# A change to a kernel

A Trainium2 kernel in Tile. Each change is traced through the code before it is run; then its result is given, and at the end why.

## The inputs

From the reference program:

~~~python
D_MODEL = 1024
BATCH = 1
SEQ = 512
DEPTH = 1
SB_HEADS = 16
SB_HEAD_DIM = 64
SB_WIDTH = SB_HEADS * SB_HEAD_DIM
RET_HEADS = 4
RET_QK_DIM = 256
RET_V_DIM = 2 * RET_QK_DIM
RET_QK_WIDTH = RET_HEADS * RET_QK_DIM
RET_V_WIDTH = RET_HEADS * RET_V_DIM
N_BRANCH = 2
BLOCK = 128
D_FF = -(-8 * D_MODEL // (3 * 256)) * 256
ROPE_BASE = 10000.0
EPS = 1e-6
N_MOD = 6
IN_SPLITS = (SB_WIDTH, 2 * SB_WIDTH, 3 * SB_WIDTH,
             3 * SB_WIDTH + RET_QK_WIDTH,
             3 * SB_WIDTH + 2 * RET_QK_WIDTH,
             3 * SB_WIDTH + 2 * RET_QK_WIDTH + RET_V_WIDTH,
             3 * SB_WIDTH + 2 * RET_QK_WIDTH + 2 * RET_V_WIDTH)
IN_WIDTH = 3 * SB_WIDTH + 2 * RET_QK_WIDTH + 2 * RET_V_WIDTH + N_BRANCH * D_MODEL
kernel_name = 'hybrid_stickbreaking_retention_block'
_drawn_inputs = setup_inputs
def setup_inputs(seed: int = 0) -> dict:
    key = jax.random.key(seed)
    ks = jax.random.split(key, 14)
    def nrm(k, shape, fan_in):
        return jax.random.normal(k, shape, jnp.float32) * (fan_in ** -0.5)
    x = jax.random.normal(ks[0], (BATCH, SEQ, D_MODEL), jnp.float32)
    c = jax.random.normal(ks[1], (BATCH, D_MODEL), jnp.float32)
    w_ada = nrm(ks[2], (DEPTH, D_MODEL, N_MOD * D_MODEL), D_MODEL)
    b_ada = 0.02 * jax.random.normal(ks[3], (DEPTH, N_MOD * D_MODEL), jnp.float32)
    g_norm1 = 1.0 + 0.02 * jax.random.normal(ks[4], (DEPTH, D_MODEL), jnp.float32)
    w_in = nrm(ks[5], (DEPTH, D_MODEL, IN_WIDTH), D_MODEL)
    b_branch = 0.02 * jax.random.normal(ks[6], (DEPTH, N_BRANCH * D_MODEL), jnp.float32)
    w_proj_sb = nrm(ks[7], (DEPTH, SB_WIDTH, D_MODEL), SB_WIDTH)
    w_proj_ret = nrm(ks[8], (DEPTH, RET_V_WIDTH, D_MODEL), RET_V_WIDTH)
    w_out = nrm(ks[9], (DEPTH, D_MODEL, D_MODEL), D_MODEL)
    g_norm2 = 1.0 + 0.02 * jax.random.normal(ks[10], (DEPTH, D_MODEL), jnp.float32)
    w_ffn_in = nrm(ks[11], (DEPTH, D_MODEL, 2 * D_FF), D_MODEL)
    w_ffn_out = nrm(ks[12], (DEPTH, D_FF, D_MODEL), D_FF)
    g_final = 1.0 + 0.02 * jax.random.normal(ks[13], (D_MODEL,), jnp.float32)
    return {'x': x, 'c': c, 'w_ada': w_ada, 'b_ada': b_ada, 'g_norm1': g_norm1,
            'w_in': w_in, 'b_branch': b_branch, 'w_proj_sb': w_proj_sb,
            'w_proj_ret': w_proj_ret, 'w_out': w_out, 'g_norm2': g_norm2,
            'w_ffn_in': w_ffn_in, 'w_ffn_out': w_ffn_out, 'g_final': g_final}
def setup_inputs(seed=0):
    import zlib
    import numpy as np
    out = dict(_drawn_inputs(seed))
    spreads = {}
    factors = {'g_norm1': 4.474, 'b_branch': 8.0, 'g_norm2': 4.448, 'g_final': 2.784}
    for name, (base, spread) in spreads.items():
        noise = np.random.default_rng([zlib.crc32(name.encode()), seed]).standard_normal(out[name].shape)
        drawn = base * np.exp(spread * noise) if base else spread * noise
        out[name] = jnp.asarray(drawn.astype(out[name].dtype))
    for name, factor in factors.items():
        out[name] = (out[name] * factor).astype(out[name].dtype)
    return out
~~~

## The kernel

This version passes the check below. Parts that the changes do not touch are left out, as marked.

~~~python
from contextlib import ExitStack
import numpy as np
import concourse.bacc as _bacc
import concourse.bass as bass
import concourse.tile as tile
from concourse import mybir
from concourse._compat import with_exitstack
from concourse.bass_utils import run_bass_kernel_spmd
F32 = mybir.dt.float32
F32R = mybir.dt.float32r
I32 = mybir.dt.int32
AF = mybir.ActivationFunctionType
ALU = mybir.AluOpType
PSUM = bass.MemoryType.PSUM
DRAM = bass.MemoryType.DRAM
P = 128
D = 1024
S = 512
KT = D // P
SBH = 16
HD = 64
RH = 4
RK = 256
RV = 512
DFF = 2816
NF = DFF // P
EPS = 1e-6
WCOLS = 1024
C_Q, C_K, C_V = 0, 1024, 2048
C_RQ, C_RK, C_RV, C_RG, C_BR = 3072, 4096, 5120, 7168, 9216
PE_SHIFT = (0,)
FF_CHUNKS = ((0, 1), (1, 2), (3, 2), (5, 2), (7, 2), (9, 2))
def weight_plan():
    plan = []
    def add(key, src, r0, nk, cols):
        plan.append((key, src, r0, nk, cols))
    def rng(a, n):
        return [(a, n)]
# ... lines 39 to 76 left out
BUFS = dict(raw=3, araw=2, whi=4, wlo=4, h=8, q=8, v=4, s=8, qp=2, o=8, t=7, ps=4, z=3, av=1, sm=12)
PLAN = weight_plan()
WIDX = {e[0]: n for n, e in enumerate(PLAN)}
ADA = (
# ... lines 81 to 86 left out
GEO = ((0, 0, 0, 512), (1, 0, 128, 384), (2, 0, 256, 256), (2, 256, 384, 128))
SEG = ((0, 1, 384, 896), (1, 2, 0, 0), (2, 1, 0, 512), (3, 0, 0, 0))
TGEO = ((0, 0), (1, 0), (2, 0), (1, 384))
TBANKW = (512, 512, 256)
# ... lines 91 to 100 left out
):
    nc = tc.nc
    cpool = ctx.enter_context(tc.tile_pool(name="cpool", bufs=1))
    wpool = ctx.enter_context(tc.tile_pool(name="wpool", bufs=1))
    apool = ctx.enter_context(tc.tile_pool(name="apool", bufs=1))
    pspool = ctx.enter_context(tc.tile_pool(name="pspool", bufs=8, space=PSUM))
    dpool = ctx.enter_context(tc.tile_pool(name="dpool", bufs=1, space=DRAM))
    uid = [0]
    def nm(s):
        uid[0] += 1
        return f"{s}_{uid[0]}"
    def ps():
        return pspool.tile([P, S], F32, tag="ps", bufs=BUFS["ps"], name=nm("ps"))
    def psa():
        return pspool.tile([P, S], F32, tag="av", bufs=BUFS["av"], name=nm("av"))
    def psz():
        return pspool.tile([P, S], F32, tag="z", bufs=BUFS["z"], name=nm("z"))
    def pair(tag):
        return apool.tile([P, 2, S], F32R, tag=tag, bufs=BUFS[tag], name=nm(tag))
    def tmp():
        return apool.tile([P, S], F32, tag="t", bufs=BUFS["t"], name=nm("t"))
    def otile():
        return apool.tile([P, S], F32, tag="o", bufs=BUFS["o"], name=nm("o"))
    def small(n, dt=F32):
        return cpool.tile([P, n], dt, tag=f"sm{n}{dt}", bufs=BUFS["sm"], name=nm("sm"))
    def f(ap):
        return ap.bitcast(F32)
    NCON = P + 48
    con = cpool.tile([P, NCON], F32, name="con")
    def table(src):
        t = wpool.tile([P, WCOLS], F32, tag="wlo", bufs=BUFS["wlo"], name=nm("table"))
        nc.sync.dma_start(t[:, : src.shape[1]], src)
        return t
    sm = cpool.tile([P, SM_N], F32, name="sm")
    cact = wpool.tile([P, D], F32, tag="whi", bufs=BUFS["whi"], name="cact")
    nc.sync.dma_start(sm, smalls)
    xpairs = [apool.tile([P, 2 * S], F32, tag="q", bufs=BUFS["q"], name=nm("x")) for _ in range(KT // 2)]
# ... lines 138 to 144 left out
    ones = cpool.tile([P, P], F32, name="ones")
    nc.vector.memset(ones, 1.0)
    eps = cpool.tile([P, 1], F32, name="eps")
    nc.vector.memset(eps, EPS)
    shifts = cpool.tile([P, KT], F32, name="shifts")
# ... lines 150 to 152 left out
    mod = cpool.tile([P, 48], F32, name="mod")
    ccol, g1b = mod[:, 0:KT], mod[:, KT : 2 * KT]
    negones = cpool.tile([P, P], F32R, name="negones")
    nc.vector.tensor_scalar_mul(negones, ones, -1.0)
    def load_raw(src, n, tag="raw"):
        raw = wpool.tile([P, WCOLS], F32, tag=tag, bufs=BUFS[tag], name=nm(tag))
        nc.sync.dma_start(raw[:, :n], src[:, :n])
        return raw
    def split(dst_hi, dst_lo, src, scale=1.0, eng=None):
        nc.scalar.activation(dst_hi, src, AF.Copy, scale=scale)
        if isinstance(scale, float) and scale == 1.0:
            return (eng or nc.vector).tensor_sub(dst_lo, src, f(dst_hi))
        return nc.vector.scalar_tensor_tensor(
            dst_lo, src, scale, f(dst_hi), op0=ALU.mult, op1=ALU.subtract
        )
    last_low = [None]
    due = []
    def weight(key, adding=False):
        idx = WIDX[key]
        _, _, _, nk, cols = PLAN[idx]
        nc_cols = sum(n for _, n in cols)
        n = nk * nc_cols
        raw = load_raw(wp[idx], n)
        hi = wpool.tile([P, WCOLS], F32R, tag="whi", bufs=BUFS["whi"], name=nm("whi"))
        lo = wpool.tile([P, WCOLS], F32R, tag="wlo", bufs=BUFS["wlo"], name=nm("wlo"))
        if adding:
            nc.scalar.activation(hi[:, :n], raw[:, :n], AF.Copy)
            low_dma(wp[idx][:, :n], hi[:, :n], lo[:, :n])
        else:
            last_low[0] = split(hi[:, :n], lo[:, :n], raw[:, :n])
        v = lambda t: t[:, :n].rearrange("p (k c) -> p k c", k=nk)
        return v(hi), v(lo)
    def mm(o, lhs, rhs, start, stop):
        return nc.tensor.matmul(o, lhs, rhs, start=start, stop=stop, skip_group_check=True).ins
    def mm3(o, lh, ll, rh, rl, start, stop):
        mm(o, lh, rh, start, False)
        mm(o, lh, rl, False, False)
        mm(o, ll, rh, False, stop)
    def gemm(o, w, acts, start=True, stop=True, t0=0, t1=S, ks=None):
        hi, lo = w
        n = len(acts)
        for k in ks or range(n):
            a = acts[k]
            ah, al = a if isinstance(a, tuple) else (a[:, 0, :], a[:, 1, :])
            mm3(o, hi[:, k, :], lo[:, k, :], ah[:, t0:t1], al[:, t0:t1],
                start and k == 0, stop and k == n - 1)
            if k == 2 and due:
                due.pop()()
    def ada_raw(n, tag):
        raws = []
        for half in range(2):
            raw = (apool if tag == "s" else wpool).tile([P, D], F32, tag=tag, bufs=BUFS[tag], name=nm(tag))
            nc.sync.dma_start(raw, wada[2 * n + half])
            raws.append(raw)
        return raws
    def ada(n, raws):
        pair_cols = []
        for raw, c in zip(raws, ADA[n]):
            col = small(1)
            nc.vector.scalar_tensor_tensor(
                raw, raw, 1.0, cact, op0=ALU.mult, op1=ALU.mult, accum_out=col
            )
            nc.vector.tensor_add(mod[:, c : c + 1], col, sm[:, SM_BADA + c : SM_BADA + c + 1])
            pair_cols.append(mod[:, c : c + 1])
        return pair_cols
    def gain(scale, g):
        a = small(1)
        nc.vector.scalar_tensor_tensor(a, scale, 1.0, g, op0=ALU.add, op1=ALU.mult)
        return a
    def sumsq(x, acc, eng=None):
        sq = tmp()[:, : x.shape[-1]]
        nc.scalar.activation(sq, x, AF.Square)
        if acc is None:
            return sq
        (eng or nc.vector).tensor_add(acc, acc, sq)
        return acc
    def colsum(o, sq, first=True, last=True):
        for b in range(4):
            mm(o[:, b : b + 1], sq[:, b * P : (b + 1) * P], ones[:, 0:1],
               first and b == 0, last and b == 3)
# ... lines 233 to 250 left out
    def rsqrt_act(v):
        y, t, w = (small(4)[:, : v.shape[-1]] for _ in range(3))
        nc.scalar.activation(w, v, AF.Ln)
        nc.scalar.activation(y, w, AF.Exp, scale=-0.5)
        nc.vector.scalar_tensor_tensor(t, y, -0.5, y, op0=ALU.mult, op1=ALU.mult)
        nc.vector.tensor_mul(t, t, v)
        nc.vector.scalar_tensor_tensor(y, t, 1.5, y, op0=ALU.add, op1=ALU.mult)
        return y, 1.0
    HALVES = (slice(0, 256), slice(256, 512))
    def rsqrt_rows(o, out):
        both = tmp()
        y, t = both[:, 0:256], both[:, 256:512]
        nc.scalar.activation(t, o, AF.Ln, scale=1.0 / D, bias=eps)
        nc.scalar.activation(y, t, AF.Exp, scale=-0.5)
        nc.vector.scalar_tensor_tensor(t, y, -0.5 / D, y, op0=ALU.mult, op1=ALU.mult)
        nc.vector.scalar_tensor_tensor(t, o, D * EPS, t, op0=ALU.add, op1=ALU.mult)
        nc.vector.scalar_tensor_tensor(out, t, 1.5, y, op0=ALU.add, op1=ALU.mult)
    def sigmoid_tables():
        return tc.keep_in_program_order(nc.scalar.preload_act_table_set("sigmoid_and_others"))
    def ln_exp_tables():
        return tc.keep_in_program_order(
            nc.scalar.preload_act_table_set("natural_log_exp_and_others")
        )
    last_diag = [None]
    def bcast(yc, o=None):
        y, cst = yc
        o = o or psz()
        for b in range(4):
            dg = cpool.tile([P, P], F32, tag="diag", bufs=3, name=nm("diag"))
            last_diag[0] = nc.vector.tensor_scalar(
                dg, ident, y[:, b : b + 1], cst, op0=ALU.mult, op1=ALU.mult
            )
            mm(o[:, b * P : (b + 1) * P], ones, dg, b == 0, b == 3)
        return o
    def rms(o, n):
        v = small(4)
        nc.vector.tensor_scalar(v, o[:, 0:4], 1.0 / n, EPS, op0=ALU.mult, op1=ALU.add)
        return rsqrt_act(v)
    def modulated(x, r, a, sh):
        xn = tmp()
        nc.vector.tensor_mul(xn, x, r)
        nc.scalar.activation(xn, xn, AF.Identity, bias=sh, scale=a)
        h = pair("h")
        split(h[:, 0, :], h[:, 1, :], xn)
        return h
    def ada_load(n):
        res = {}
        for half in (1, 0) if n == 0 else (0, 1):
            raw = apool.tile([P, D], F32, tag="s", bufs=BUFS["s"], name=nm("sraw"))
            nc.sync.dma_start(raw, wada[2 * n + half])
            res[half] = raw
        return res
    def start_weight(kt):
        raw = load_raw(wp[WIDX[("start", kt)]], WCOLS)
        hi = wpool.tile([P, WCOLS], F32R, tag="whi", bufs=BUFS["whi"], name=nm("whi"))
        lo = wpool.tile([P, WCOLS], F32R, tag="wlo", bufs=BUFS["wlo"], name=nm("wlo"))
        return raw, hi, lo
# ... lines 308 to 311 left out
    nc.sync.dma_start(con[:, P:], consts[:, P:NCON])
    cols_, mods, ts, hs = {}, {}, {}, []
    def dot(n, half):
        col = small(1)
        raw = raws[n][half]
        nc.vector.scalar_tensor_tensor(
            raw, raw, 1.0, cact, op0=ALU.mult, op1=ALU.mult, accum_out=col
        )
        cols_[n, half] = col
    def dot_pe(n):
        o = ps()
        for k in range(KT):
            mm(o[:, 0:64], raws[n][0][:, k * P : (k + 1) * P], ccol[:, k : k + 1].to_broadcast([P, 64]),
               k == 0, k == KT - 1)
        cols_[n, 0] = o[:, 0:1]
    def mod_shift(n):
        sh = shifts[:, n : n + 1] if n else small(1)
        b = SM_BADA + n
        nc.scalar.activation(sh, cols_[n, 0], AF.Identity, bias=sm[:, b : b + 1])
        mods[n, 0] = sh
    def mod_gain(n):
        a = small(1)
        nc.scalar.activation(a, cols_[n, 1], AF.Identity, bias=g1b[:, n : n + 1],
                             scale=sm[:, SM_G1 + n : SM_G1 + n + 1])
        mods[n, 1] = a
    def w_hi(n):
        raw, hi, _ = wts[n]
        nc.scalar.activation(hi, raw, AF.Copy)
    def w_lo(n):
        raw, hi, lo = wts[n]
        nc.vector.tensor_sub(lo, raw, f(hi))
    ALL = slice(0, S)
    def h_t(n, hv=ALL):
        if n == len(ts):
            ts[n] = otile()
        nc.vector.scalar_tensor_tensor(ts[n][:, hv], xts[n][:, hv], mods[n, 1], r1[:, hv],
                                       op0=ALU.mult, op1=ALU.mult)
    def h_hi(n, hv=ALL):
        if n == len(hs):
            hs.append(pair("h"))
        nc.scalar.activation(hs[n][:, 0, hv], ts[n][:, hv], AF.Identity, bias=mods[n, 0])
    def h_lo(n):
        nc.vector.scalar_tensor_tensor(
            hs[n][:, 1, :], ts[n], mods[n, 0], f(hs[n][:, 0, :]), op0=ALU.add, op1=ALU.subtract
        )
    with tc.manual_schedule(engines={nc.vector.engine, nc.scalar.engine, nc.tensor.engine}):
        nc.scalar.preload_act_table_set("natural_log_exp_and_others")
        busy = ps()
        def keep_busy(n, busy=busy):
            for _ in range(n):
                mm(busy, negones, negones[:, 0:1].to_broadcast([P, S]), True, True)
# ... lines 363 to 377 left out
        sq = {}
        for j in range(KT):
# ... lines 380 to 386 left out
            if j == 1:
                nc.vector.tensor_copy(cact[:, 0:S], cb[0])
            elif j == 6:
                nc.scalar.activation(cact[:, S:], cb[1], AF.Copy)
        s0, s1 = (psz()[:, 0:256] for _ in range(2))
        h0, h1 = HALVES
        def column_sums(o, hv, js):
            for j in js:
                mm(o, ones, sq[j][:, hv], j == 5, j == 7)
# ... lines 396 to 410 left out
        nc.scalar.activation(ts[0][:, h1], ts[0][:, h1], AF.Identity, bias=mods[0, 0])
        hs.append(pair("h"))
        w_hi(1)
        qk_ps = [ps() for _ in range(3)] + [psa()]
        v_ps = [ps()] + [psz() for _ in range(3)]
        def qk_products(w, act, hv, start=False, stop=False, banks=range(4)):
            for i in banks:
                mm(qk_ps[i][:, hv], w[:, i * P : (i + 1) * P], act[:, hv], start, stop)
        def v_products(act, w, blocks, start=False, stop=False):
            for b in blocks:
                mm(v_ps[b], act[:, b * P : (b + 1) * P], w[:, 512:], start, stop)
        for kt in range(KT):
# ... lines 423 to 427 left out
                dot(nx, 0)
            if kt:
                h_lo(kt)
            raw, hi, lo = wts[kt]
            ah, al = hs[kt][:, 0, :], hs[kt][:, 1, :]
            z = kt == KT - 1
            if kt == 0:
                for n, hv in enumerate(HALVES):
                    qk_products(raw, ts[0], hv, n == 0)
                    v_products(ts[0], raw, (2 * n, 2 * n + 1), True)
            elif z:
                for b in range(4):
                    v_products(ah, hi, (b,))
                    v_products(ah, lo, (b,))
                    v_products(al, hi, (b,), False, True)
                for i in range(4):
                    qk_products(hi, ah, ALL, banks=(i,))
                    qk_products(lo, ah, ALL, banks=(i,))
                    qk_products(hi, al, ALL, False, True, banks=(i,))
            else:
                qk_products(hi, ah, ALL)
                qk_products(lo, ah, ALL)
                if nx + 1 in PE_SHIFT:
                    dot_pe(nx + 1)
                v_products(ah, hi, range(4))
                v_products(ah, lo, range(4))
                qk_products(hi, al, ALL, False, z)
                v_products(al, hi, range(4), False, z)
            if kt == 5:
                nc.scalar.activation(hs[0][:, 0, :], ts[0], AF.Copy)
            elif z:
                nc.vector.tensor_sub(hs[0][:, 1, :], ts[0], f(hs[0][:, 0, :]))
            if nx < KT:
                dot(nx, 1)
                mod_shift(nx)
                mod_gain(nx)
                h_t(nx)
                h_hi(nx)
                w_lo(nx)
            if nx + 1 < KT:
                w_hi(nx + 1)
    rope = table(consts[:, NCON : NCON + 2 * S])
    cosT, sinT = rope[:, 0:S], rope[:, S : 2 * S]
    o_sb = [None] * 8
    sbq, sbk, sbv = {}, {}, {}
    def sb_qk_store(p, qp, kp):
        qhl, khl = pair("qp"), pair("qp")
        split(qhl[:, 0, :], qhl[:, 1, :], qp, 0.125)
        split(khl[:, 0, :], khl[:, 1, :], kp)
        kt_ = pair("q")
        for hf in range(2):
            r = slice(hf * HD, hf * HD + HD)
            qt = pair("q")
            nc.sync.dma_start(f(qt[0:HD]), f(qhl[r]))
            nc.sync.dma_start(f(qt[HD:P]), f(qhl[r]))
            nc.sync.dma_start(f(kt_[0:HD, hf, :]), f(khl[r, 0, :]))
            nc.sync.dma_start(f(kt_[HD:P, hf, :]), f(khl[r, 1, :]))
            sbq[2 * p + hf] = qt
            sbk[2 * p + hf] = kt_[:, hf, :]
    def sb_qk(p):
        qp, kp = ps(), ps()
        gemm(qp, weight(("sq", p)), hs)
        gemm(kp, weight(("sk", p)), hs)
        low = last_low[0]
        sb_qk_store(p, qp, kp)
        return low
    def causal(t, c):
        ap = t[:, :, c : c + P]
        nc.gpsimd.affine_select(
            ap, ap, pattern=[[0, 2], [1, P]], compare_op=ALU.is_ge, fill=0.0, base=0, channel_multiplier=-1
        )
    def sticks():
        sets = []
        for _ in range(2):
            big, rest = [raw_quarter("s") for _ in range(2)], tmp()
            for t in big:
                nc.gpsimd.memset(t[:, 511:1024:512], 0.0)
                nc.gpsimd.memset(t[:, 895:896], 0.0)
            nc.gpsimd.memset(rest[:, 255:512:256], 0.0)
            sets.append((big[0], rest[:, 0:256], big[1], rest[:, 256:512]))
        return sets
    def sb_front(h):
        q, k = sbq[h], sbk[h]
        z = [psz(), psz(), psz()]
        for i, bank, c, _ in reversed(SEG):
            w = (i + 1) * P
            for n in range(2):
                head_pe[h] = mm(z[bank][:, c : c + w], q[:, n, i * P : (i + 1) * P], k[:, 0:w],
                                n == 0 and c == 0, n == 1)
        n4, n1, b4, b1 = stick_sets[h % 2]
        for segs in ((3,), (2, 0), (1,)):
            for (t4, t1), scale in (((n4, n1), -1.0), ((b4, b1), 1.0)):
                for i, bank, c, at in (SEG[i] for i in segs):
                    w = (i + 1) * P - 1
                    t = t1 if i == 1 else t4
                    nc.scalar.activation(t[:, at : at + w], z[bank][:, c : c + w], AF.Sigmoid, scale=scale)
        return n4, n1, b4, b1
    def sb_scan(n4, n1, b4, b1):
        for n, b, d in ((n4, b4, diag), (n1, b1, diag[:, 640:896])):
            w = n.shape[-1]
            nc.vector.tensor_tensor_scan(n[:, ::-1], n[:, ::-1], d[:, ::-1], 0.0, op0=ALU.mult, op1=ALU.max)
            nc.vector.tensor_mul(b[:, 0 : w - 1], b[:, 0 : w - 1], n[:, 1:w])
    def sb_turn(n4, n1, b4, b1):
        at = [ps(), ps(), psa()]
        for i, _, _, a in reversed(SEG):
            t = b1 if i == 1 else b4
            for j in range(i + 1):
                bank, c = TGEO[j]
                c += (i - j) * P
                nc.tensor.transpose(at[bank][:, c : c + P], t[:, a + j * P : a + (j + 1) * P], ident)
        avs = {}
        for bank in (1,0,2):
            w = TBANKW[bank]
            avs[bank] = hl = pair("s")
            ins = split(hl[:, 0, :w], hl[:, 1, :w], at[bank][:, :w])
        return avs, ins
    def sb_out(h, avs):
# ... lines 545 to 559 left out
    def sb_sums():
        while late_sums:
            dst, own, u, u2 = late_sums.pop()
            nc.vector.tensor_add(dst[own], u[own], u2[own])
    head_pe = {}
    def rotary(p1, p2):
        res = []
        for c1, c2, op in ((cosT, sinT, ALU.subtract), (sinT, cosT, ALU.add)):
            m1, m2 = tmp(), tmp()
            nc.vector.tensor_mul(m1, p1, c1)
            nc.vector.tensor_mul(m2, p2, c2)
            nc.vector.tensor_tensor(m1, m1, m2, op=op)
            hl = pair("q")
            split(hl[:, 0, :], hl[:, 1, :], m1)
            res.append(hl)
        return res
    def tok_proj_wide(banks, ws):
        for part, key in enumerate(ws):
            hi, lo = weight(key)
            for k in range(2):
                h = hs[2 * part + k]
                a, z = part == 0 and k == 0, part == 3 and k == 1
                for b in range(4):
                    c = slice(b * P, (b + 1) * P)
                    mm(banks[b], h[:, 0, c], hi[:, k, :], a, False)
                    mm(banks[b], h[:, 0, c], lo[:, k, :], False, False)
                    mm(banks[b], h[:, 1, c], hi[:, k, :], False, z)
    def ret_v(banks):
        vt = [pair("v") for _ in range(4)]
        for t, o in zip(vt, banks):
            split(t[:, 0, :], t[:, 1, :], o)
        return vt
    def ret_scores(h, qk):
# ... lines 593 to 601 left out
        for j in (3, 2, 1, 0):
            bank, c, t0, w = GEO[j]
            if bank not in st:
                st[bank] = pair("s")
            hl = st[bank]
            split(hl[:, 0, c : c + w], hl[:, 1, c : c + w], z[bank][:, c : c + w],
                  gk[:, h * 4 + j : h * 4 + j + 1])
        for bank, c, _, _ in reversed(GEO):
            causal(st[bank], c)
        return st
    def ret_scale(h, ssq):
        v = small(4)
        nc.vector.tensor_mul(v, ssq, gq2[:, h * 4 : h * 4 + 4])
        nc.vector.tensor_scalar(v, v, 1.0, EPS, op0=ALU.mult, op1=ALU.add)
        y, cst = rsqrt(v)
        nc.vector.scalar_tensor_tensor(y, y, cst, gq[:, h * 4 : h * 4 + 4], op0=ALU.mult, op1=ALU.mult)
        return y
# ... lines 619 to 631 left out
    def ret_silu(h):
        banks = [ps() for _ in range(4)]
        tok_proj_wide(banks, [("rg", h, part) for part in range(4)])
        sgs = []
        for o in banks:
            sg = tmp()
            nc.scalar.activation(sg, o, AF.Silu)
            sgs.append(sg)
        return sgs
    def ret_gate(h, banks, y, sgs, between=lambda: None):
        for b, (o, sg) in enumerate(zip(banks, sgs)):
            nc.vector.scalar_tensor_tensor(sg, o, y[:, b : b + 1], sg, op0=ALU.mult, op1=ALU.mult)
        ys = []
        for e, o in enumerate((psz(), psz(), psz(), psa())):
            for b, sg in enumerate(sgs):
                nc.tensor.transpose(o[:, b * P : (b + 1) * P], sg[:, e * P : (e + 1) * P], ident)
            hl = pair("s")
            ins = split(hl[:, 0, :], hl[:, 1, :], o)
            ys.append(hl)
            between()
        return ys
    spill = dpool.tile([8, P, S], F32, name="spill")
    gspill = dpool.tile([8, P, S], F32, name="gspill")
    vspill = dpool.tile([8, P, 2, S], F32, name="vspill")
    def ret_proj(h, ys, before=lambda i: None):
        for i in range(4):
            before(i)
            hi, lo = weight(("pr", h, i))
            for c in range(2):
                o = ps()
                gemm(o, (hi[:, :, c * P : (c + 1) * P], lo[:, :, c * P : (c + 1) * P]), ys)
                t = otile()
                nc.scalar.activation(t, o, AF.Copy)
# ... lines 665 to 668 left out
    def gate(i):
        o = ps()
        gemm(o, weight(("br", i), True), hs)
        two = wpool.tile([P, WCOLS], F32, tag="araw", bufs=BUFS["araw"], name=nm("g"))
        g = two[:, :S]
        nc.scalar.activation(g, o, AF.Sigmoid, bias=sm[:, SM_BB + i : SM_BB + i + 1])
        return g, two[:, S:]
    def ret_mix(d):
        g, r = gate(8 + d)
        nc.sync.dma_start(r, spill[d])
        late_mixes.append((d, g, r))
    late_mixes = []
    def ret_mixed():
        while late_mixes:
            d, g, r = late_mixes.pop()
            nc.vector.tensor_mul(g, g, r)
            nc.sync.dma_start(spill[d], g)
    gains2 = []
    later = list(range(8, 24))
    def ada_early(tag="araw"):
        n = later.pop(0)
        return n, ada_raw(n, tag)
    def ada_after(ins, loaded=None):
        with tc.issue_after(ins.ins):
            n, raws = loaded or ada_early()
            sh, sc = ada(n, raws)
            if 12 <= n < 20:
                j = n - 12
                gains2.append((gain(sc, sm[:, SM_G2 + j : SM_G2 + j + 1]), sh))
    def quarter(tag):
        return pair(tag).rearrange("p a b -> p (a b)")
    def tiles(t):
        return t.rearrange("p (k c) -> p k c", k=4)
    def raw_quarter(tag):
        return apool.tile([P, 2 * S], F32, tag=tag, bufs=BUFS[tag], name=nm(tag))
    def wtile(tag):
        if tag in ("s", "h", "q", "v"):
            return quarter(tag)
        return wpool.tile([P, WCOLS], F32R, tag=tag, bufs=BUFS[tag], name=nm(tag))
    def low_dma(src, hi, lo):
        nc.scalar.activation(lo, f(hi), AF.Copy, scale=-1.0)
        nc.gpsimd.dma_start(lo, src.bitcast(F32R), accum_op=ALU.add)
        return hi, lo
    def split_dma(src, hi, lo):
        return low_dma(src, high(src, hi), lo)
    def high(t, hi):
        nc.scalar.activation(hi, t, AF.Copy)
        return hi
    def low(t, hi, lo):
        last_low[0] = nc.vector.tensor_sub(lo, t, f(hi))
        return hi, lo
    def sv_acts():
        def part_of(lo, kh, th):
            return [hs[4 * kh + k][:, lo, th * 256 : th * 256 + 256] for k in range(4)]
        acts = {}
        for key, kh, th in (("A11", 0, 0), ("A12", 1, 0), ("A22", 1, 1)):
            acts[key] = part_of(0, kh, th), part_of(1, kh, th)
        def part_h(kh, th):
            return [(ts[4 * kh + k][:, th * 256 : th * 256 + 256], shift(4 * kh + k)) for k in range(4)]
        def shift(n):
            return shifts[:, n : n + 1]
        def parts(t, tag):
            n = 2 if tag == "o" else 4
            his, los = [], []
            for k in range(0, 4, n):
                hi, lo = (
                    apool.tile([P, n * 256], F32R, tag=tag, bufs=BUFS[tag], name=nm(tag)) for _ in range(2)
# ... lines 736 to 742 left out
        def s_sum(dst, x, sc, y, op0, op1):
            for k in range(4):
                d = slice(k * 256, k * 256 + 256)
                u, v = (t[:, d] if hasattr(t, "shape") else t[k][0] for t in (x, y))
                nc.vector.scalar_tensor_tensor(dst[:, d], u, sc[k], v, op0=op0, op1=op1)
# ... lines 748 to 752 left out
        both = cpool.tile([P, 4], F32, name="both")
# ... lines 754 to 763 left out
        yield
        acts["S3"] = parts(s3, "qp")
        s_sum(t, a12, high_k, t, ALU.add, ALU.subtract)
        yield
        acts["S4"] = parts(t, "o")
        yield
    def sv_raw(name, half, c, piece, tag):
        if tag == "s":
            r = raw_quarter(tag)
        else:
            r = wpool.tile([P, WCOLS], F32, tag=tag, bufs=BUFS[tag], name=nm(tag))
        nc.sync.dma_start(r, wp[WIDX[name, half, c, piece]])
        return r
    def sv_parts(raw, dma=False, tags=("whi", "wlo")):
        hi, lo = wtile(tags[0]), wtile(tags[1])
        return split_dma(raw, hi, lo) if dma else low(raw, high(raw, hi), lo)
    def sv_product(key, pieces, banks=None):
        ah, al = sacts[key]
        first = banks is None
        banks = banks or [ps(), ps()]
        for n, (hi, lo) in enumerate(pieces):
            for k in range(2):
# ... lines 786 to 794 left out
    def sv_store(n, hc, srcs):
        for g in range(2):
            vt = vts[2 * hc + g, n] = pair("v" if hc == 0 else "s")
            for b in range(2):
                t4 = vt[:, b, :].rearrange("p (r s d) -> p r s d", r=2, s=4)
                src = srcs[b][:, g * 256 : g * 256 + 256].rearrange("p (r s d) -> p r s d", r=2, s=2)
                split(t4[:, :, 0:4:3, :], t4[:, :, 1:3, :], src)
            if hc:
                nc.sync.dma_start(vspill[2 * g + n], f(vt))
    rvts, rsgs = {}, {}
    def rv_store(n, hc, srcs):
        for b in range(2):
            if hc:
                sg = srcs[b]
                nc.scalar.activation(sg, sg, AF.Silu)
                rsgs[2 * n + b] = sg
            else:
                vt = rvts[2 * n + b] = pair("v")
                split(vt[:, 0, :], vt[:, 1, :], srcs[b])
    PI = range(2)
    def sub(a, b, out):
        for x, y, o in zip(a, b, out):
            nc.vector.tensor_sub(o, x, y)
    def seven(name, h, gate, store, scores=lambda: None, outs=lambda: None, first=False, early=3):
        w1, b11, b12, b22 = [], [], [], []
        def ahead(i):
            if i == 0 and not b11:
                b11.extend(sv_raw(name, 0, 0, n, "s") for n in PI)
                b12.extend(sv_raw(name, 0, 1, n, "araw") for n in PI)
            elif i == 1 and not w1:
                w1.extend(sv_parts(r, False, ("whi", "wlo") if first else "vv") for r in b11)
            elif i == 2:
                b22.extend(sv_raw(name, 1, 1, n, "s") for n in PI)
            elif i == 3 and not first:
                sub(b12, b11, b11)
        def copied(z, us):
            for t, o in zip(us, z):
                nc.scalar.activation(t, o, AF.Copy)
            return us
# ... lines 834 to 844 left out
        if not first:
            x = sv_product("A11", w1)
        z = copied(x, [ps() for _ in PI])
        w2 = [sv_parts(r) for r in b21]
        loaded = [ada_early("s") for _ in range(early)]
# ... lines 850 to 853 left out
        for two in loaded:
            ada_after(last_low[0], two)
        sv_product("S2", w6, z)
        u2 = copied(z, [tmp() for _ in PI])
# ... lines 858 to 873 left out
    def quarter_product(key, w, o, first=False):
        hi, lo = (tiles(t) for t in w)
        ah, al = sacts[key]
        for i in PI:
            c, oc = slice(i * P, i * P + P), o[:, i * 256 : i * 256 + 256]
            for k in range(4):
                mm3(oc, hi[:, k, c], lo[:, k, c], ah[k], al[k],
                    first and i == 0 and k == 0, i == 1 and k == 3)
    def quarters(key, between, late, biases=(None, None)):
        def load(half, c, tag):
            r = wpool.tile([P, WCOLS], F32, tag=tag, bufs=BUFS[tag], name=nm(tag))
            nc.sync.dma_start(r, wp[WIDX[(*key, half, c)]])
            return r
        def turned(t):
            return t.rearrange("p (f h c) -> p h f c", f=2, h=2)
        def as_two(o):
            return o.rearrange("p (f c) -> p f c", f=2)
        def take(out, o, bias):
            if bias is None:
                return nc.scalar.activation(out, as_two(o), AF.Copy)
            for f_ in PI:
                nc.scalar.activation(out[:, f_], as_two(o)[:, f_], AF.Identity, bias=bias[f_])
# ... lines 896 to 902 left out
        nc.vector.tensor_sub(b22, b22, b11)
        x, z, v = ps(), ps(), ps()
        quarter_product("A11", w1, x, True)
        nc.scalar.activation(z, x, AF.Copy)
# ... lines 907 to 933 left out
    def ret_qk(h, between):
        k, q = (rotary(t[:, 0:S], t[:, S:]) for t in quarters(("qk", h), between, h == 1))
        return q + k
    def early_gates(g):
        col = SM_BB + 4 * g
        biases = [[sm[:, col + 2 * c + f_ : col + 2 * c + f_ + 1] for f_ in PI] for c in PI]
        for c, t in zip((1, 0), quarters(("gates", g), lambda: None, False, biases)):
            d = 4 * g + 2 * c
            nc.sync.dma_start(gspill[d : d + 2].rearrange("k p c -> p k c"), t.rearrange("p (k c) -> p k c", k=2))
# ... lines 943 to 962 left out
    def last_gate():
        ys = ret_gate(3, *outs, sgs)
        table_load.append(sigmoid_tables())
        return ys
    seven("sv", 3, last_gate, sv_store, first=True, early=2)
    act_table = table_load[0]
    diag = table(consts[:, NCON + 2 * S :])
    stick_sets = sticks()
    def sb_v(g):
        sbv[g] = [pair("v") for _ in PI]
        for n, vt in enumerate(sbv[g]):
            nc.sync.dma_start(f(vt), vspill[2 * (g - 2) + n])
    sbv.update({g: [vts[g, n] for n in PI] for g in PI})
    mixes = [(ret_mix, d) for d in range(8)]
    def mix(n):
        for _ in range(n):
            fn, d = mixes.pop(0)
            fn(d)
    for p in PI:
        low_ = sb_qk(p)
        for _ in range(1):
            ada_after(low_)
    fronts = {}
    def heads(h):
        with tc.issue_after(act_table.ins):
            ins = act_table
            if h:
                if h % 8 == 1 and h > 8:
                    sb_v(2)
                    sb_v(3)
                avs, ins = sb_turn(*fronts.pop(h - 1))
            if h < 16:
                fronts[h] = sb_front(h)
                sb_scan(*fronts[h])
            with tc.issue_after(ins.ins):
                sb_sums()
                ret_mixed()
            if h:
                if h % 2:
                    o_sb[h // 2] = otile()
                due.append(lambda: sb_out(h - 1, avs))
    for h in range(17):
        heads(h)
        p = h // 2 + 2
        if p > 7:
            mix(1)
            if h == 16:
                ret_mixed()
            if h == 16:
                sb_sums()
        elif h in (5, 9, 11):
            mix(1)
        else:
            low_ = sb_qk(p)
            if h in (2, 4, 6):
                ada_after(low_)
    acts = []
    for j in range(8):
        hl = pair("q" if j < 4 else "s")
        split(hl[:, 0, :], hl[:, 1, :], o_sb[j])
        acts.append(hl)
    ms = []
    for d in range(8):
        o = ps()
        gemm(o, weight(("ps", d)), acts)
        r, t = tmp(), tmp()
        nc.sync.dma_start(r, spill[d])
        nc.sync.dma_start(t, gspill[d])
        nc.scalar.activation(t, t, AF.Sigmoid)
        nc.vector.tensor_mul(t, t, o)
        nc.vector.tensor_add(t, t, r)
        hl = pair("h")
        ins = split(hl[:, 0, :], hl[:, 1, :], t)
        ms.append(hl)
        if later:
            ada_after(ins)
    ln_exp_tables()
    def half_colsum(sq, half):
        o = psz()
        for b in range(2):
            c = half.start + b * P
            mm(o[:, b : b + 1], sq[:, c : c + P], ones[:, 0:1], b == 0, b == 1)
        return o
    def half_scale(o, then=lambda: None):
        v = small(4)[:, 0:2]
        nc.vector.tensor_scalar(v, o[:, 0:2], 1.0 / D, EPS, op0=ALU.mult, op1=ALU.add)
        then()
        y, cst = rsqrt_act(v)
        dgs = []
        for b in range(2):
            dg = cpool.tile([P, P], F32, tag="diag", bufs=3, name=nm("diag"))
            nc.vector.tensor_scalar(dg, ident, y[:, b : b + 1], cst, op0=ALU.mult, op1=ALU.mult)
            dgs.append(dg)
        return dgs
    def half_bcast(dgs):
        r = psz()
        for b in range(2):
            mm(r[:, b * P : (b + 1) * P], ones, dgs[b], b == 0, b == 1)
        return r[:, 0:256]
    def half_rms(sq, half):
        return half_bcast(half_scale(half_colsum(sq, half)))
    x1 = [None] * 8
    def residual(d, o, gcol, hv=slice(0, S)):
        return nc.vector.scalar_tensor_tensor(
            x1[d][:, hv], o[:, hv], mod[:, gcol + d : gcol + d + 1], x1[d][:, hv],
            op0=ALU.mult, op1=ALU.add,
        )
# ... lines 1070 to 1073 left out
    def parted(t):
        return t.rearrange("p (k h c) -> p k h c", k=2, h=2)
    def high7(key, src, tags):
        acts7[key] = two = [quarter(t) for t in tags]
        for n, t in enumerate(two):
            ins = nc.scalar.activation(
                parted(t)[:, :, 0, :], src[:, n * S : n * S + S].rearrange("p (k c) -> p k c", k=2), AF.Copy
            )
        return ins.ins
    def low7(key, src, halves=(0, 1)):
        for n in halves:
            t = parted(acts7[key][n])
            ins = nc.vector.tensor_sub(
                t[:, :, 1, :], src[:, n * S : n * S + S].rearrange("p (k c) -> p k c", k=2), f(t[:, :, 0, :])
            )
        return ins.ins
    def act7(key, k):
        t = acts7[key][k // 2]
        c = k % 2 * S
        return t[:, c : c + 256], t[:, c + 256 : c + S], t[:, c : c + S]
    WIDE, LOWD = 2, (2,)
    ready = {}
    raws_of, sums_of = {}, {}
    def load_ff(p, half, c, tag):
        if tag in ("h", "q"):
            r = raw_quarter(tag)
            nc.sync.dma_start(r, wp[WIDX["ff", p, half, c]])
            return r
        r = wpool.tile([P, WCOLS], F32, tag=tag, bufs=BUFS[tag], name=nm(tag))
        nc.sync.dma_start(r, wp[WIDX["ff", p, half, c]])
        return r
    SUM = {5: ((0, 1), (0, 0)), 6: ((1, 1), 5), 4: ((1, 0), 6), 7: ((1, 1), (0, 1))}
    def load_raws(p, quarters):
        raw = raws_of.setdefault(p, {})
        for q in quarters:
            if q not in raw:
                raw[q] = load_ff(p, *q, "araw" if q[1] else "raw")
    def sums(p, **tags):
        raw, t = raws_of[p], sums_of.setdefault(p, {})
        for key, tag in tags.items():
            n = int(key[1])
            a, b = SUM[n]
            t[n] = raw_quarter(tag)
            ins = nc.vector.tensor_sub(t[n], raw[a], t[b] if b in t else raw[b])
        return ins.ins
    def prepare(p, n, tags=None):
        if n < 3:
            load_raws(p, [(n - 1, 0)])
            hi, lo = (wtile(t) for t in tags or " sh"[n] * 2)
            raw = raws_of[p][n - 1, 0]
            w = (low(raw, high(raw, hi), lo) if p >= WIDE and n in LOWD else
                 low_dma(wp[WIDX["ff", p, n - 1, 0]], high(raw, hi), lo))
        elif n == 3:
            raw = raws_of[p][1, 1] if p >= WIDE else load_ff(p, 1, 1, "raw")
            w = low(raw, high(raw, wtile("whi")), wtile("wlo"))
        else:
            t = sums_of[p][n]
            w = low(t, high(t, wtile("whi")), wtile("wlo"))
        ready[p, n] = w
    def prepare_item(it):
# ... lines 1134 to 1139 left out
        if p > 1 and n == (5 if p >= WIDE else 6):
            sums(p, t5="s", t6="s")
        elif p > 1 and n == 7:
            sums(p, t7="h")
        elif n == 4 and 4 not in sums_of[p]:
            sums(p, t4="h")
        prepare(p, n)
        if p > 1 and n == 1:
            load_raws(p, [(0, 1), (1, 1)])
        elif n == 2 and 6 in sums_of.get(p, {}):
            sums(p, t4="h")
    SEVEN = {1: "A11", 2: "A12", 3: "S4", 4: "A22", 5: "S1", 6: "S2", 7: "S3"}
    part = {}
    def product(p, n, o, first, last, at=None, then=None, late=None):
# ... lines 1154 to 1177 left out
    def wide_product(p, n, banks, first, last):
        hi, lo = (tiles(t) for t in ready.pop((p, n)))
        for i, o in enumerate(banks):
            c = slice(i * P, (i + 1) * P)
            for k in range(4):
                mm(o, hi[:, k, c], act7(SEVEN[n], k)[2], first and k == 0, False)
        for i, o in enumerate(banks):
            c = slice(i * P, (i + 1) * P)
            for k in range(4):
                mm(o[:, 256:S], lo[:, k, c], act7(SEVEN[n], k)[0], False, last and k == 3)
    def both_sums(banks, t=None):
        t = t or tmp()
        for i, o in enumerate(banks):
            c = t[:, i * 256 : i * 256 + 256]
            nc.scalar.activation(c, o[:, 0:256], AF.Copy)
            nc.vector.tensor_add(c, c, o[:, 256:S])
        return t
    def both_added(t, banks, u=None):
        u = u or t
        for part_ in (0, 256):
            for i, o in enumerate(banks):
                c = slice(i * 256, i * 256 + 256)
                nc.vector.tensor_add(u[:, c], (t if part_ == 0 else u)[:, c], o[:, part_ : part_ + 256])
        return u
    def run_wide(p, n):
        d = part.setdefault(p, {})
        alone = "s0" in d
        if n == (6 if alone else 1):
            d["z"] = [ps(), ps()]
        elif n == 5:
            d["v"] = [ps(), ps()]
        elif n == 2:
            d["y"] = [psz(), psz()]
        banks = d["v" if n in (3, 5) else "y" if n == 2 else "z"]
        wide_product(p, n, banks, n in (1, 5, 2) or alone and n == 6, n in (2, 3, 4))
        added = (lambda b: both_added(d["p1"], b, tmp())) if alone else both_sums
        if n == 1:
            d["p1"] = both_sums(banks)
        elif n == 5:
            d["p5"] = both_sums(banks)
        elif n == 6:
            d["u2"] = added(banks)
        elif n == 2:
            s0 = both_added(d["p1"], banks)
            nc.scalar.activation(s0, s0, AF.Silu)
        elif n == 7:
            u3 = added(banks)
            nc.vector.tensor_add(d["p5"], d["p5"], u3)
        elif n == 3:
            both_added(d["u2"], banks)
            nc.vector.tensor_mul(d["u2"], d["u2"], d["s0" if alone else "p1"])
        elif n == 4:
            c21 = added(banks)
            nc.scalar.activation(c21, c21, AF.Silu)
            nc.vector.tensor_mul(c21, c21, d["p5"])
            store_act(p, d["u2"], c21)
    def store_act(p, *halves):
        tag = "h" if chunk_of[p] % 2 else "s"
        hi, lo = pair(tag), pair(tag)
        for hv, t in zip(HALVES, halves):
            split(hi[:, :, hv], lo[:, :, hv], t.rearrange("p (a b) -> p a b", a=2))
        ff_acts[chunk_of[p]] += [(hi[:, i, :], lo[:, i, :]) for i in range(2)]
        del part[p]
    def run_product(p, n):
        if p >= WIDE:
            return run_wide(p, n)
        d = part.setdefault(p, {})
        if n in (1, 4):
            d["xy"[n > 1]] = ps()
        elif n in (5, 6, 7):
            d[" vzw"[n - 4]] = psz()
        product(p, n, d[" xxvyvzw"[n]], n not in (2, 3), n not in (1, 5))
        take_out(p, n)
    def take_out(p, n):
        d = part[p]
        if n == 1:
            d["p1"] = tmp()
            nc.scalar.activation(d["p1"], d["x"], AF.Copy)
        elif n == 2:
            d["s0"] = tmp()
            nc.scalar.activation(d["s0"], d["x"], AF.Silu)
        elif n == 6:
            d["u2"] = tmp()
            nc.vector.tensor_add(d["u2"], d["z"], d["p1"])
        elif n == 5:
            d["c22"] = tmp()
            nc.scalar.activation(d["c22"], d["v"], AF.Copy)
        elif n == 7:
            d["u3"] = tmp()
            nc.vector.tensor_add(d["u3"], d["w"], d["u2"])
            nc.vector.tensor_add(d["c22"], d["c22"], d["u3"])
        elif n == 4:
            nc.vector.tensor_add(d["u3"], d["y"], d["u3"])
            nc.scalar.activation(d["u3"], d["u3"], AF.Silu)
        elif n == 3:
            nc.vector.tensor_add(d["u2"], d["v"], d["u2"])
            nc.vector.tensor_mul(d["u2"], d["u2"], d["s0"])
            nc.vector.tensor_mul(d["u3"], d["u3"], d["c22"])
            store_act(p, d["u2"], d["u3"])
    def out_weight(c, i):
        idx = WIDX["fo", c, i]
        nk = PLAN[idx][3]
        n = nk * 256
        raw = load_raw(wp[idx], n)[:, :n]
        hi, lo = wtile("whi")[:, :n], wtile("wlo")[:, :n]
        split(hi, lo, raw)
        return [
            tuple(t.rearrange("p (k c) -> p k c", k=nk)[:, :, j * P : (j + 1) * P] for t in (hi, lo))
            for j in range(2)
        ]
    def run_out(c, i, j):
        o = psa() if j else psz()
        gemm(o, ready["out", c, i].pop(0), ff_acts[c])
        residual(2 * i + j, o, 40)
    NP, NC, AHEAD = NF // 2, len(FF_CHUNKS), 4
    chunk_of = {p: c for c, (p0, n) in enumerate(FF_CHUNKS) for p in range(p0, p0 + n)}
    ff_acts = {c: [] for c in range(NC)}
    FIRST = [(0, 1), (0, 2), (1, 1), (0, 4), (1, 2), (0, 6), (0, 5), (0, 7)]
# ... lines 1296 to 1316 left out
    for d in range(4):
        o = ps()
        gemm(o, weight(("wo", d)), ms)
        res = residual(d, o, 16)
        sq = tmp() if d else None
# ... lines 1322 to 1326 left out
        with tc.issue_after(last_sq.ins), tc.issue_after(res.ins):
            if d == 0:
                prepare(0, 1, "qq")
                sums(0, t5="s", t6="s", t4="s", t7="s")
            elif d == 1:
                prepare(0, 2, "qq")
                t0 = sums_of[0]
                ready[0, 4] = low(t0[4], high(t0[4], wtile("s")), wtile("s"))
            elif d == 2:
                prepare(1, 1, "qq")
                ready[0, 6] = low(t0[6], high(t0[6], wtile("s")), wtile("s"))
    tail = range(4, 8)
    banks = {d: ps() for d in tail}
    wts = {d: weight(("wo", d)) for d in tail}
    h0, h1 = HALVES
    with tc.manual_schedule(engines={nc.vector.engine, nc.scalar.engine, nc.tensor.engine}):
        def wo(d, hv, ks):
            gemm(banks[d][:, hv], wts[d], ms, t0=hv.start, t1=hv.stop, ks=ks)
        def square(d, hv):
            sq = tmp()[:, 0:256]
            nc.scalar.activation(sq, x1[d][:, hv], AF.Square)
            return sq
        def add_square(sq, hv):
            nc.vector.tensor_add(acc[:, hv], acc[:, hv], sq)
        def scaled(m, kh, ks, hv, r):
            for k in ks:
                a, sh = gains2[4 * kh + k]
                xn = m[:, k * 256 : (k + 1) * 256]
                nc.vector.tensor_mul(xn, x1[4 * kh + k][:, hv], r)
                nc.scalar.activation(xn, xn, AF.Identity, bias=sh, scale=a)
# ... lines 1357 to 1395 left out
        b_hi = high(first, wtile("whi"))
# ... lines 1397 to 1402 left out
        k5 = high(t0[5], wtile("whi"))
# ... lines 1404 to 1465 left out
        k6 = high(t1[6], wtile("whi"))
# ... lines 1467 to 1471 left out
        held = sums(1, t4="h")
    def after_opening():
        hold = ExitStack()
        for ins in (held, held_act, held_pe):
            hold.enter_context(tc.issue_after(ins))
        return hold
# ... lines 1478 to 1495 left out
    FULL, LAST = range(3), range(3, 8)
# ... lines 1497 to 1504 left out
    with tc.manual_schedule(engines={nc.vector.engine, nc.scalar.engine, nc.tensor.engine}):
        banks = {d: ps() if d < 7 else psa() for d in LAST}
        def out_half(d, hv, ks=None):
            gemm(banks[d][:, hv], wts[d], acts, t0=hv.start, t1=hv.stop, ks=ks)
        def out_sq(d, hv):
            sq = tmp()[:, 0:256]
            nc.scalar.activation(sq, x1[d][:, hv], AF.Square)
            return sq
        r = tmp()
        gfh = cpool.tile([P, P], F32, tag="diag", bufs=3, name=nm("gfh"))[:, 0:8]
        nc.vector.tensor_scalar(gfh, sm[:, SM_GF : SM_GF + 8], -0.5 / D, None, op0=ALU.mult)
        def roots(o, out, t, e):
            nc.scalar.activation(t, o, AF.Ln, scale=1.0 / D, bias=eps)
            nc.scalar.activation(t, t, AF.Exp, scale=-0.5)
            nc.vector.tensor_mul(e, t, t)
            nc.vector.scalar_tensor_tensor(e, o, D * EPS, e, op0=ALU.add, op1=ALU.mult)
            nc.vector.scalar_tensor_tensor(out, e, -3.0 * D, t, op0=ALU.add, op1=ALU.mult)
        fin = {
            (hv.start, half): wpool.tile([P, WCOLS], F32, tag=tag, bufs=BUFS[tag], name=nm("fin"))
# ... lines 1524 to 1526 left out
        def gained(d, hv):
            piece = fin[hv.start, d // 4][:, d % 4 * 256 : d % 4 * 256 + 256]
            nc.scalar.activation(piece, x1[d][:, hv], AF.Copy, scale=gfh[:, d : d + 1])
        def norm(d):
            two = fin[0, d // 4][:, d % 4 * 256 : (d % 4 + 2) * 256].rearrange("p (k t) -> p k t", k=2)
            nc.vector.tensor_mul(two, two, r[:, h0].unsqueeze(1).to_broadcast([P, 2, 256]))
            nc.sync.dma_start(columns[d * P : (d + 2) * P, :].rearrange("(k p) t -> p k t", k=2), two)
        def row_sums(o, sq, first=False, last=False):
            for b in range(2):
                mm(o[:, b : b + 1], sq[:, b * P : (b + 1) * P], ones[:, 0:1], first and b == 0, last and b == 1)
        def turned_round(half, b, ks):
            for k in ks:
                nc.tensor.transpose(
                    rows[half, b][:, k * P : (k + 1) * P],
                    fin[256, half][:, k * 256 + b * P : k * 256 + b * P + P], ident,
                )
# ... lines 1543 to 1545 left out
        def out_h1(d):
            residual(d, banks[d], 40, h1)
            sqs[d] = out_sq(d, h1)
# ... lines 1549 to 1648 left out
def kernel(**inputs):
# ... lines 1650 to 1652 left out
    aps = [nc.dram_tensor(n, a.shape, mybir.dt.from_np(a.dtype), kind="ExternalInput").ap()
           for n, a in ins.items()]
    o = nc.dram_tensor("out_0_dram", (D, S), F32, kind="ExternalOutput").ap()
# ... lines 1656 to 1663 left out
~~~

## The check

Each version is built for the chip and then run in the instruction-level simulator with its race detector on. The run must end, and the outputs must be finite and agree with the reference within bounds. A version can fail by a data race, a semaphore race, a deadlock, NaN or inf, wrong values, a read of memory that it has not written, or a refusal by the build. The simulator fills memory that was never written with NaN and refuses most reads of bytes that still belong to an earlier tile. Tile gives a tile its slot at its first write; tiles of one tag take their slots in the order in which the code first writes them, while other ready work may be reordered; a deadlock over slots is found when the kernel is built.

## Change 1, to the kernel above

~~~diff
--- before.py
+++ after.py
@@ -1010,8 +1010,8 @@
                 ret_mixed()
             if h == 16:
                 sb_sums()
-        elif h in (5, 9, 11):
-            mix(1)
+        elif h % 2:
+            mix(h in (5, 9, 11))
         else:
             low_ = sb_qk(p)
             if h in (2, 4, 6):
~~~

### Trace

1. There is one hunk, in the `for h in range(17)` loop. The branch `elif h in (5, 9, 11): mix(1)` becomes `elif h % 2: mix(h in (5, 9, 11))`. For odd h below 12 no `sb_qk(p)` is called any more; h = 5, 9, 11 still mix. It touches the calls of `mix`, `sb_qk` and `ada_after`, hence, through `sb_qk`, tags q, qp, raw, whi, wlo and ps, and the `due` list that `gemm` drains.

2. Trips, with `p = h // 2 + 2`. Before: `sb_qk` at h = 0(p2), 1(p2), 2(p3), 3(p3), 4(p4), 6(p5), 7(p5), 8(p6), 10(p7). After: h = 0, 2, 4, 6, 8, 10 with p = 2 to 7. The calls at 1, 3 and 7 go; they were repeats of a pair already made. Every `sbq`/`sbk` entry from 4 to 15 is still filled: `heads(4)` reads pair 2, made at h = 0, and `heads(14)` reads pair 7, made at h = 10. No key is missing.

3. Is `mix(False)` legal? `range(False)` is empty and `range(True)` has one trip. Mixes: 5, 9, 11 give three, h = 12 to 16 give five. Total 8 equals `len(mixes)`. `ada_after` at h in (2, 4, 6) is on even trips, so its count is unchanged. These close.

4. What else did the removed calls carry? `heads(h)` ends with `due.append(lambda: sb_out(h - 1, avs))`, and only `if k == 2 and due: due.pop()()` in `gemm` runs it. Before, every trip after `heads` held at least one gemm, so `due` never held two entries. After, h = 1 runs no gemm. `due` = [out(0)] survives into `heads(2)`, which appends out(1). Then `sb_qk(3)` pops from the end: out(1) inside the `qp` gemm, out(0) inside the `kp` gemm. The same happens at h = 3/4 and 7/8. The closures hold their own h and avs, so the reversal alone does not mix up values.

5. Does the delay fit the slots of tag s, with `s=8`? `sticks()` makes two sets of two `raw_quarter("s")`: 4 slots, live until head 15's turn. `sb_turn` makes `hl = pair("s")` for three banks: 3 slots. One head in flight: 7 of 8. Two heads in flight: 4 + 3 + 3 = 10.

6. By hand: `heads(1)` runs `sb_turn` of head 0, taking slots 5, 6, 7 for avs(0). `heads(2)` runs `sb_turn` of head 1 in the order (1, 0, 2). Its bank 1 pair takes slot 8. Its bank 0 pair must wait until an avs(0) tile is released, which takes the reads in out(0). Those reads are written later, behind out(1).

7. Can the scheduler pull out(0) forward? Its matmuls need avs(0), `sbv` and an output PSUM tile. Other ready work may be reordered, but tiles of one tag are first written in code order, so out(0)'s accumulator follows out(1)'s. out(1) needs avs(1): banks 0 and 2 have no slot until out(0) has read avs(0). If the accumulator comes from `psa` (`av=1`), or out(1)'s first matmul reads bank 0 or 2, the circle closes: avs(1) waits for out(0), out(0) for out(1)'s tile, out(1) for avs(1).

8. The body of `sb_out` is left out, so its tag and matmul order are not shown. An escape exists: a tag with a spare slot, and a first matmul that reads only bank 1. For tag ps (4) the order would be at0, at1, qp, out(1), kp, out(0). at0 stays held because its split has no slot, so out(0) would also need `qp` or another bank freed first. Narrow, but not excluded.

9. Remaining tags. v: `sb_v(2)` and `sb_v(3)` at `heads(9)` replace groups 0 and 1; the last reads of these are in out(7) and out(6). Both pop in `sb_qk(6)` at h = 8, so this closes. q: fewer tiles than before, three per pair in 8 slots, so no new pressure. o: `o_sb[0]` is made at h = 1 before either out uses it. `late_sums` is drained by a `while` loop and tolerates two entries.

10. Weighing: no operand becomes illegal and no value changes. The new fact is two heads' avs alive together, 10 tiles of tag s against 8 slots, with the releasing reads queued behind work that needs the missing slots. A cycle over slots found at the build is the likeliest outcome; only the unseen accumulator of `sb_out` could let head 0's products slip ahead.

Verdict before the run: it deadlocks (chance of passing: 21 in 100).

### Result

The version deadlocked.

~~~text
DeadlockException: Deadlock detected!
Tile s_861_4791 (needed by I-4792, InstActivation from kernel.py::162) is waiting for a slot of tag 's' of pool 'apool' (bufs=8); all of that tag's slots are held by s_789_4429, s_790_4430, s_792_4437, s_793_4438, s_850_4742, s_851_4745, s_852_4748, s_860_4788.
Tile av_871_4837 (needed by I-4838, InstMatmult from kernel.py::186) is waiting for a slot of tag 'av' of pool 'pspool' (bufs=1); all of that tag's slots are held by av_859_4777.
Tile z_939_5168 (needed by I-5172, InstMatmult from kernel.py::186) is waiting for a slot of tag 'z' of pool 'pspool' (bufs=3); all of that tag's slots are held by z_906_5007, z_907_5008, z_938_5167.
Tile ps_901_4986 (needed by I-4989, InstMatmult from kernel.py::537) is waiting for a slot of tag 'ps' of pool 'pspool' (bufs=4); all of that tag's slots are held by ps_857_4775, ps_890_4937, ps_891_4938, ps_900_4985.
Tile whi_962_5293 (needed by I-5295, InstActivation from kernel.py::162) is waiting for a slot of tag 'whi' of pool 'wpool' (bufs=4); all of that tag's slots are held by cact_71, whi_912_5034, whi_918_5077, whi_944_5196.
Tile raw_1006_5528 (needed by I-5529, InstDMACopy from kernel.py::159) is waiting for a slot of tag 'raw' of pool 'wpool' (bufs=3); all of that tag's slots are held by raw_1000_5485, raw_961_5291, raw_967_5334.
Tile v_1017_5588 (needed by I-5590, InstDMACopy from kernel.py::974) is waiting for a slot of tag 'v' of pool 'apool' (bufs=4); all of that tag's slots are held by v_750_4197, v_751_4202, v_784_4379, v_785_4384.
If the tiles on a line above must be live at the same time, raise bufs= for their tag or give some of them another tag.
  line 1656, in kernel: with tile.TileContext(nc) as tc:
~~~

## Trying a fix

Steps 4 to 7 found this: s_861 is head 1's bank 0; s_850 to s_852 are head 0's avs. Counting names, av_871 is likely out(1)'s accumulator, behind av_859. Trips 1, 3 and 7 must run `due` themselves; restoring the repeated `sb_qk` would undo the change.

~~~diff
--- before.py
+++ after.py
@@ -1013,4 +1013,6 @@
         elif h % 2:
             mix(h in (5, 9, 11))
+            while due:
+                due.pop()()
         else:
             low_ = sb_qk(p)
~~~

Trips 1, 3 and 7 now write the pending `sb_out` before the next `sb_turn`, so tag s holds at most 4 + 3 tiles and the av tiles again alternate between a turn and its out. On 5, 9 and 11 the gate's gemm has emptied `due`, so the loop does nothing. The hidden body of `sb_out` might rely on running inside a gemm, but its operands exist by then. The q and v tags gain no pressure. Chance of passing: 88 in 100.

The patched version passed the check.

The patched version passed, though it was not run on a chip: `due` is emptied before the next turn. This cures the fault; trips 1, 3 and 7 give up placing `sb_out` inside a gemm. That `sb_out` runs outside one was a guess, now borne out. "must" is too strong: draining in `heads` before `sb_turn` might serve, untested. "at most 4 + 3" is too low: the next head's bank 1 pair can take slot 8.

## Why change 1 failed

The deciding rule is stated in the check: a tile takes its slot at its first write, and tiles of one tag are first written in code order, so a tile that waits for a slot also holds back every later tile of its tag, even one that the slot-freeing work needs. Before the change, the repeated `sb_qk(p)` on trips 1, 3 and 7 protected these lines, since its gemms ran the pending `sb_out`.

On a chip. The build stops while the instructions are being ordered, so no program exists and nothing reaches a chip.

The trace in hindsight. Steps 4 to 6 decided it: the missing gemm, two heads in flight, and the bank 0 split without a slot. The message shows the same wait.

Steps 7 and 8 rested on the left-out `sb_out`. The count of names makes it very likely that its accumulator sits in tag av with one slot, which shuts the escape through tag ps. The reversed pop order was probably not needed: with head 0 first, its accumulator would likely wait for the same av tile (not run). The pass of the patched version agrees with step 2, that no key goes missing, and with step 9 on tags v and q.

To carry over. When a change removes work from some loop trips, check whether that work also ran a deferred queue, and count the tiles of each tag held when two trips' deferred readers are pending, PSUM tags with one slot included.
